# A change to a kernel

A Trainium2 kernel in Tile. Each change is traced through the code before it is run; then its result is given, and at the end why.

## The inputs

From the reference program:

~~~python
D_MODEL = 1024
BATCH = 1
SEQ = 512
DEPTH = 1
N_MIXERS = 4
QBLOCK = 128
NORM_EPS = 1e-6
NEG_BIG = -1e30
F32 = jnp.float32
DA_HEADS = 8
DA_HEAD_DIM = 64
DA_IN_WIDTH = 3 * DA_HEADS * 2 * DA_HEAD_DIM
NSA_HEADS = 16
NSA_KV_GROUPS = 2
NSA_HEAD_DIM = 64
NSA_QBLOCK = 64
CMP_BLOCK = 32
CMP_STRIDE = 16
CMP_HIDDEN = 256
SEL_BLOCK = 64
N_SELECT = 8
WINDOW = 512
NSA_IN_WIDTH = NSA_HEADS * NSA_HEAD_DIM + 6 * NSA_KV_GROUPS * NSA_HEAD_DIM + 3 * NSA_HEADS
GDN_HEADS = 8
GDN_HEAD_DIM = 128
GDN_CHUNK = 64
GDN_IN_WIDTH = 4 * GDN_HEADS * GDN_HEAD_DIM + 2 * GDN_HEADS
CONV_WIDTH = 4
LRU_WIDTH = D_MODEL
LRU_BLOCKS = 4
LRU_C = 8.0
N_GROUPS = 4
EXPERTS_PER_GROUP = 4
N_EXPERTS = N_GROUPS * EXPERTS_PER_GROUP
TOP_K_IN_GROUP = 2
D_EXPERT = 512
CTX_LEN = 256
GRID_W = 64
F_WIDTH = D_MODEL // 2
F_GROUPS = 4
F_GROUP_DIM = F_WIDTH // F_GROUPS
HEAD_DIM = 64
NA_WIDTH = D_MODEL - F_WIDTH
NA_HEADS = NA_WIDTH // HEAD_DIM
MIX_WIDTH = F_WIDTH + NA_WIDTH
WIN_ROWS_MAX = 8
def setup_inputs(seed=0):
    out = dict(first_inputs(seed))
    for name, value in second_inputs(seed + 1).items():
        if name != "x":
            out[name + "_2"] = value
    return out
def setup_inputs(seed=0):
    import zlib
    import numpy as np
    out = dict(_drawn_inputs(seed))
    spreads = {}
    factors = {'norm_ffn': 2.993,
     'da_q_norm': 4.668,
     'da_k_norm': 3.983,
     'da_lambda_q1': 2.874,
     'da_lambda_k2': 7.724,
     'da_subln': 3.412,
     'moe_b_group': 4.564,
     'moe_b_router': 8.0,
     'ctx_2': 2.855,
     'norm_g_2': 7.559,
     'b_ada_2': 3.702,
     'q_norm_g_2': 8.0,
     'k_norm_g_2': 8.0,
     'rel_bias_2': 40.174}
    for name, (base, spread) in spreads.items():
        noise = np.random.default_rng([zlib.crc32(name.encode()), seed]).standard_normal(out[name].shape)
        drawn = base * np.exp(spread * noise) if base else spread * noise
        out[name] = jnp.asarray(drawn.astype(out[name].dtype))
    for name, factor in factors.items():
        out[name] = (out[name] * factor).astype(out[name].dtype)
    return out
~~~

## The kernel

This version passes the check below. Parts that the changes do not touch are left out, as marked.

~~~python
import math
from contextlib import ExitStack
import numpy as np
import concourse.bass as bass
import concourse.tile as tile
from concourse import mybir
from concourse._compat import with_exitstack
F16 = mybir.dt.float16
F32 = mybir.dt.float32
I32 = mybir.dt.int32
AF = mybir.ActivationFunctionType
ALU = mybir.AluOpType
AX = mybir.AxisListType
PSUM = bass.MemoryType.PSUM
DRAM = bass.MemoryType.DRAM
P = 128
T = 512
D = 1024
NT = 4
KD = 8
EPS = 1e-6
NEG = -1e30
SW = 256.0
NE = 16
CAP = 96
NHALF = 257
def _table(items):
    t, n = {}, 0
    for name, w in items:
        t[name] = (n, n + w)
        n += w
    return t, n
COLS, NSMALL = _table((("qg", 1), ("kg", 1), ("subln", 1), ("g2", 8), ("cx", 8), ("cc", 8),
                       ("bada", 24), ("lam", 256), ("rb", 20), ("wr", 160), ("gffn", 8)))
CC, NCST = _table((("ident", 128), ("tri", 128), ("iota", CAP), ("lt4", 16), ("rc", 20), ("e96", NE), ("sel", 2),
                   ("hs", 8), ("gqs", 8), ("gks", 8)))
MASTER0 = 256.0
def _consts():
    c = np.zeros((P, NCST), np.float32)
    def put(name, a):
        c[:, CC[name][0]:CC[name][1]] = np.broadcast_to(np.asarray(a, np.float32), (P, CC[name][1] - CC[name][0]))
# ... lines 42 to 57 left out
    put("rc", np.concatenate([3.0 - np.arange(4), np.tile(1.0 - np.arange(4), 4)]))
# ... lines 59 to 77 left out
def _window(rel):
    q = np.arange(P)
    k = np.arange(256)
    dr = k[None, :] % 8 - q[:, None] % 8 + 7
    dc = np.clip(k[None, :] // 8 - 8 - q[:, None] // 8, -15, 15) + 15
    return rel[:, dr, dc].transpose(1, 0, 2).reshape(P, 8 * 256)
@with_exitstack
def block_kernel(ctx: ExitStack, tc: tile.TileContext, a, out, dbg=None):
    nc = tc.nc
    const = ctx.enter_context(tc.tile_pool(name="const", bufs=1))
    big = ctx.enter_context(tc.tile_pool(name="big", bufs=1))
    wk = ctx.enter_context(tc.tile_pool(name="wk", bufs=1))
    tiny = ctx.enter_context(tc.tile_pool(name="tiny", bufs=3))
    psm = ctx.enter_context(tc.tile_pool(name="psm", bufs=3, space=PSUM))
    pst = ctx.enter_context(tc.tile_pool(name="pst", bufs=2, space=PSUM))
    pss = ctx.enter_context(tc.tile_pool(name="pss", bufs=3, space=PSUM))
    dram = ctx.enter_context(tc.tile_pool(name="dram", bufs=1, space=DRAM))
    def bank(kind, name):
        return {"mm": psm, "tp": pst, "sc": pss}[kind].tile([P, 512], F32, tag=kind, name=name)
    def slot(name, dt=F32):
        t = big.tile([P, 2048], F32, tag="slot", bufs=18, name=name)
        return t if dt == F32 else t.bitcast(dt)
    class View:
        def __init__(self, parts):
            self.parts, self.n = parts, parts[0].shape[1]
        def __getitem__(self, idx):
            k = idx[1]
            if isinstance(k, slice):
                assert (k.stop - 1) // self.n == k.start // self.n
                i = k.start // self.n
                return self.parts[i][(idx[0], slice(k.start - i * self.n, k.stop - i * self.n)) + idx[2:]]
            return self.parts[k // self.n][(idx[0], k % self.n) + idx[2:]]
    def rows(name, n=NT):
        return View([slot(f"{name}{i}").rearrange("p (t d) -> p t d", t=2) for i in range(n // 2)])
    def hl_slots(name):
        ts = [slot(f"{name}{i}", F16).rearrange("p (v k t) -> p v k t", v=2, k=4) for i in range(2)]
        return ts, View([t[:, 0] for t in ts]), View([t[:, 1] for t in ts])
    def w4(name, dt=F32):
        t = wk.tile([P, D], F32, tag="w4", bufs=5, name=name)
        return t if dt == F32 else t.bitcast(dt)
    def w2(name):
        return wk.tile([P, 512], F32, tag="w2", bufs=6, name=name)
    def sqt(name):
        return wk.tile([P, 512], F32, tag="sq", bufs=2, name=name)
    def h15(name):
        return wk.tile([P, 768], F16, tag="h15", bufs=5, name=name)
    def mm(o, lhsT, rhs, start, stop):
        nc.tensor.matmul(o, lhsT=lhsT, rhs=rhs, start=start, stop=stop)
    def mm3(o, lh, ll, rh, rl, first, last):
        mm(o, lh, rh, first, False)
        mm(o, lh, rl, False, False)
        mm(o, ll, rh, False, last)
    def stt(o, in0, sc, in1, op0=ALU.mult, op1=ALU.add):
        return nc.vector.scalar_tensor_tensor(o, in0, sc, in1, op0=op0, op1=op1)
    def hilo(h, l, src, scale=1.0):
        nc.scalar.activation(h, src, AF.Copy, scale=scale)
        if isinstance(scale, float) and scale == 1.0:
            return nc.vector.tensor_tensor(l, src, h, op=ALU.subtract)
        return stt(l, src, scale, h, op1=ALU.subtract)
    x_in = rows("x_in")
    cst = const.tile([P, NCST], F32, name="cst")
    gmixB = w4("gmixB")
    sm = const.tile([P, NSMALL], F32, name="sm")
    def S(name, i=0, n=1):
        lo = COLS[name][0]
        return sm[:, lo + i:lo + i + n]
    def K(name, i=0, n=None):
        lo, hi = CC[name]
        return cst[:, lo + i:(hi if n is None else lo + i + n)]
    ident = K("ident")
    mhalf = const.tile([P, 8], F32, name="mhalf")
    nc.gpsimd.memset(mhalf, -0.5)
    def load(src, name, parts=1, q=None, between=()):
        n = 2048 // src.shape[2]
        ts = [slot(f"{name}{i}") for i in range(-(-src.shape[1] // n))]
        step = max(n // parts, 1)
        for i in range(0, src.shape[1], step):
            w = min(step, src.shape[1] - i)
            o = ts[i // n][:, i % n * src.shape[2]:(i % n + w) * src.shape[2]].rearrange("p (k n) -> p k n", k=w)
            (q or nc.sync).dma_start(o, src[:, i:i + w])
            if i // step < len(between):
                between[i // step]()
        return ts
    def cols(w, c):
        return w[:, c * 512:(c + 1) * 512].rearrange("(k p) n -> p k n", p=P)
    def rsqrt(ss, n, mult, eps, name):
        u = tiny.tile([P, n], F32, tag=f"rs{n}", name=name + "u")
        nc.vector.tensor_scalar(u, ss, mult, eps, op0=ALU.mult, op1=ALU.add)
        r = tiny.tile([P, n], F32, tag=f"rr{n}", name=name + "r")
        nc.gpsimd.tensor_tensor(r, u, mhalf[:, :n], op=ALU.pow)
        return r
    def row_squares(src, name):
        ss = tiny.tile([P, 1], F32, tag="ss", name=name + "ss")
        junk = sqt(name + "j").bitcast(F16)
        nc.scalar.activation(junk, src, AF.Square, accum_out=ss)
        return ss
    def row_rstd(src, name, scale=1.0):
        ss = row_squares(src, name)
        return rsqrt(ss, 1, 1.0 / (D * scale * scale), EPS / (scale * scale), name)
    def transpose_to(o, in_, n=P):
        nc.tensor.transpose(o, in_, ident[:n, :n])
    def flip_half(src, h, l, t, nm, scale, g):
        pt = bank("tp", f"{nm}{t}{g}")
        for k in range(4):
            transpose_to(pt[:, k * P:(k + 1) * P], src[:, (g * 4 + k) * P:(g * 4 + k + 1) * P])
        o = (slice(None), slice(g * 4, g * 4 + 4), slice(t * P, (t + 1) * P))
        hilo(h[o], l[o], pt.rearrange("p (k t) -> p k t", k=4), scale)
    def flip_rows(src, h, l, t, nm, scale):
        for g in range(2):
            flip_half(src, h, l, t, nm, scale, g)
    class Fill:
        def __init__(self, gen, total):
            self.gen, self.total, self.done, self.live = gen, total, 0, True
        def step(self, n=1):
            for _ in range(n):
                if self.live:
                    try:
                        next(self.gen)
                        self.done += 1
                    except StopIteration:
                        self.live = False
        def upto(self, frac):
            while self.live and self.done < frac * self.total:
                self.step()
        def drain(self):
            while self.live:
                self.step()
    def run_all(*gens):
        for g in gens:
            for _ in g:
                pass
    class Weights:
        def __init__(self, src, name, scale=SW, parts=1, q=None, between=(), pool=()):
            self.r = load(src, name, parts, q, between)
            self.s = []
            self.name, self.scale, self.pool, self.i = name, scale, pool, 0
            self.pieces = 2 * len(self.r)
# ... lines 215 to 230 left out
        def w(self):
            self.piece(self.pieces)
            return [View([t[:, v].rearrange("p (k n) -> p k n", n=512) for t in self.s]) for v in range(2)]
    DQ = 1.0 / (64.0 * SW)
    def heads_norm(ps, o, name, desc):
        sq = sqt(name + "sq")
        nc.scalar.activation(sq, ps, AF.Square)
        ss = tiny.tile([P, 8], F32, tag="ss8", name=name + "ss8")
        nc.vector.reduce_sum(ss, sq.rearrange("p (h d) -> p h d", d=64), axis=AX.X)
        r = rsqrt(ss, 8, 1.0 / 64, EPS / (desc * desc), name)
        return lambda: nc.vector.tensor_tensor(o.rearrange("p (h d) -> p h d", d=64), ps.rearrange("p (h d) -> p h d", d=64),
                                               r[:, :, None].to_broadcast([P, 8, 64]), op=ALU.mult)
    def pairs_T(nats, gain, th, tl, name):
        n = len(nats) * P
        for j in range(4):
            pt = bank("tp", f"{name}p{j}")
            for t, nat in enumerate(nats):
                transpose_to(pt[:, t * P:(t + 1) * P], nat[:, j * P:(j + 1) * P])
            hilo(th[:, j, :n], tl[:, j, :n], pt[:, :n], gain(j))
            yield
    def project(ah, al, t, w, name, kk=range(KD), every=KD, dense=False, then=()):
        ps = bank("sc" if dense and (t + dense) % 2 == 0 else "mm", name)
        s = slice(t * P, (t + 1) * P)
        for i, k in enumerate(kk):
            mm3(ps, ah[:, k, s], al[:, k, s], w[0][:, k, :], w[1][:, k, :], k == kk[0], k == kk[-1])
            if i % every == every - 1 and k != kk[-1]:
                yield
                while then:
                    then.pop()()
        return ps
    def turn(norm, nat, s, o, row=None):
        def go():
            norm()
            if row is not None:
                v = nat.rearrange("p (h d) -> p h d", d=64)
                nc.vector.tensor_tensor(v, v, row[:, None, :].to_broadcast([P, 8, 64]), op=ALU.mult)
            hilo(s[:, :512], s[:, 512:], nat, 64.0 if row is None else 1.0)
            nc.sync.dma_start_transpose(o, s)
        return go
# ... lines 270 to 291 left out
    def proj_plain(ah, al, n, w, evac, nm, nxt, every, late, dense=False):
        for t in range(n):
            ps = yield from project(ah, al, t, w.w, f"{nm}{t}", every=every, dense=dense)
            if t == 0 and late:
                yield from late.pop()
            evac(t, ps)
            if nxt:
                nxt.piece(-(-4 // n))
            yield
    _, hTh, hTl = hl_slots("hT")
    W = {}
    start = ExitStack()
    start.enter_context(tc.manual_schedule())
    def load_x(t):
        nc.sync.dma_start(x_in[:, t, :], a["x"][t * P:(t + 1) * P, :])
# ... lines 307 to 314 left out
    def x_scale(t):
        rs0[t] = row_rstd(x_in[:, t, :], f"n{t}")
    def x_norm(t):
        stt(x_in[:, t, :], x_in[:, t, :], rs0[t], gmixB, op1=ALU.mult)
    def x_flip(t, g):
        flip_half(x_in[:, t, :], hTh, hTl, t, "hp", 64.0, g)
    def q0_part(t, p):
        if p == 0:
            q0ps[t] = bank("sc" if t == 3 else "mm", f"q0{t}")
        w = W["q0"].s[p // 2].rearrange("p v (k n) -> p v k n", n=512)
        ts = slice(t * P, (t + 1) * P)
        for k in (2 * p, 2 * p + 1):
            mm3(q0ps[t], hTh[:, k, ts], hTl[:, k, ts], w[:, 0, k % 4, :], w[:, 1, k % 4, :], k == 0, k == KD - 1)
    def x_half(t):
        x_flip(t, 0)
        x_flip(t, 1)
# ... lines 331 to 359 left out
    lp = const.tile([P, 2], F32, name="lp")
# ... lines 361 to 364 left out
    csil = const.tile([P, KD, 32], F32, name="csil")
# ... lines 366 to 368 left out
    le = const.tile([P, 2], F32, name="le")
    nc.scalar.activation(le, lp, AF.Exp)
    lam = const.tile([P, 1], F32, name="lam")
    lt = const.tile([P, 1], F32, name="lt")
    nc.vector.tensor_sub(lt, le[:, 0:1], le[:, 1:2])
    nc.vector.tensor_scalar(lam, lt, 0.2, -1.0, op0=ALU.add, op1=ALU.mult)
    gq = const.tile([P, 8], F32, name="gq")
    gk = const.tile([P, 8], F32, name="gk")
# ... lines 377 to 380 left out
    wog = const.tile([P, 1], F32, name="wog")
    nc.vector.tensor_scalar_mul(wog, S("subln"), 0.8 * SW)
    tri = const.tile([P, P], F16, name="tri")
    nc.vector.tensor_copy(tri, K("tri"))
    ones = const.tile([P, P], F16, name="ones")
    nc.gpsimd.memset(ones, 1.0)
    misc = const.tile([P, 1152], F32, tag="misc", name="misc_a")
    master = misc[:, :512]
    nc.gpsimd.dma_start(master, a["master"])
    wrg = S("wr", 0, 160).rearrange("p (k n) -> p k n", k=KD)
    stt(wrg, wrg, 1.0 / 64.0, S("gffn", 0, 8)[:, :, None].to_broadcast([P, KD, 20]), op1=ALU.mult)
    start.close()
    vx = [slot(f"v{hf}", F16).rearrange("p (v t n) -> p v t n", v=2, t=NT) for hf in range(2)]
    QK = [None, None]
    def proj_qkv(hf, every, nxt):
# ... lines 396 to 399 left out
        yield from proj_heads(hTh, hTl, NT, W[f"q{hf}"], lambda j: gq[:, hf * 4 + j:hf * 4 + j + 1], qk[0], qk[1], DQ,
                              f"q{hf}", W[f"k{hf}"], every, late, None if hf else q0ps, not hf)
        if hf == 0:
            W["q1"] = Weights(cols(a["da_w_in"], 1), "wq1")
        yield from proj_heads(hTh, hTl, NT, W[f"k{hf}"], lambda j: gk[:, hf * 4 + j:hf * 4 + j + 1], qk[2], qk[3], DQ,
                              f"k{hf}", W[f"v{hf}"], every, late, None, 0 if hf else 2,
                              turned=QK[1][1].rearrange("p v j t -> p (v j) t") if hf else None)
        if hf == 0:
            W["k1"] = Weights(cols(a["da_w_in"], 3), "wk1")
        def evac(t, ps):
            hilo(vh[:, t, :], vl[:, t, :], ps, 1.0 / SW)
        yield from proj_plain(hTh, hTl, NT, W[f"v{hf}"], evac, f"v{hf}", nxt, every, late, not hf)
    def qkslot(hf):
        QK[hf] = [slot(f"{x}k{hf}", F16).rearrange("p (v j t) -> p v j t", v=2, j=4) for x in "qk"]
    def attention(hf, fill, last=None):
# ... lines 415 to 420 left out
        def scores(h, i):
            n = P * (i + 1)
            nm = f"{hf * 4 + h}{i}"
            pscs = [bank("sc", f"s{nm}{c}") for c in range(2)]
            for step in range(3):
                for c in range(2):
                    r = slice(c * 64, c * 64 + 64)
                    A = (qh, qh, ql)[step]
                    B = (kh, kl, kh)[step]
                    mm(pscs[c][:, :n], A[r, h, i * P:(i + 1) * P], B[r, h, :n], step == 0, step == 2)
            st[h, i] = pscs
        def soft1(h, i):
# ... lines 433 to 436 left out
            if i == 0:
                sums_h[h] = tiny.tile([P, 2, 4], F32, tag="sums", name="sums" + nm)
            sums = sums_h[h]
            pex = []
            for c, ps in enumerate(st[h, i]):
                z = w2(f"z{nm}{c}")
                mx = tiny.tile([P, 1], F32, tag="mx", name=f"mx{nm}{c}")
# ... lines 444 to 448 left out
        def soft2(h, i):
            n = P * (i + 1)
            nm = f"{hf * 4 + h}{i}"
            pex, sums = st[h, i], sums_h[h]
            rho = tiny.tile([P, 1], F32, tag="rho", name="rho" + nm)
            nc.vector.reciprocal(rho, sums[:, 1, i:i + 1])
            nc.vector.tensor_scalar(rho, rho, sums[:, 0, i:i + 1], lam, op0=ALU.mult, op1=ALU.mult)
            stt(pex[0][:, :n], pex[1][:, :n], rho, pex[0][:, :n])
            st[h, i] = pex[0]
        def flip(h, i):
            n = P * (i + 1)
            nm = f"{hf * 4 + h}{i}"
            pd = st[h, i]
            pt = bank("tp", "pt" + nm)
            for b in range(i + 1):
                transpose_to(pt[:, b * P:(b + 1) * P], pd[:, b * P:(b + 1) * P])
            pth, ptl = h15("pth" + nm), h15("ptl" + nm)
            hilo(pth[:, :n], ptl[:, :n], pt[:, :n], 256.0)
            st[h, i] = (pth, ptl)
        def values(h, i):
            if i == 0:
                pos[h] = bank("mm", f"o{hf * 4 + h}")
            pth, ptl = st.pop((h, i))
            hs = slice(h * P, (h + 1) * P)
            for b in range(i + 1):
                bs = slice(b * P, (b + 1) * P)
                mm3(pos[h][:, i * P:(i + 1) * P], pth[:, bs], ptl[:, bs], vh[:, b, hs], vl[:, b, hs], b == 0, b == i)
        def norm_o(h):
# ... lines 477 to 480 left out
            ss = tiny.tile([P, 4], F32, tag="oss", name=f"oss{head}")
            nc.vector.reduce_sum(ss, sq.rearrange("p (h d) -> p h d", d=P), axis=AX.X)
            ep = tiny.tile([P, 4], F32, tag="oep", name=f"oep{head}")
            s0 = sums_h[h][:, 0, :]
            stt(ep, s0, EPS * 128.0 * 16384.0 ** 2, s0, op1=ALU.mult)
            nc.vector.tensor_tensor(ss, ss, ep, op=ALU.add)
            r = rsqrt(ss, 4, 65536.0 / (128.0 * 16384.0 ** 2), 0.0, f"or{head}")
            pos[h] = (po, r)
        def scale_o(h):
            head = hf * 4 + h
            po, r = pos[h]
            on = w2(f"on{head}")
            nc.vector.tensor_tensor(on.rearrange("p (h d) -> p h d", d=P), po.rearrange("p (h d) -> p h d", d=P),
                                    r[:, :, None].to_broadcast([P, 4, P]), op=ALU.mult)
            pos[h] = on
        def flip_o(h):
            head = hf * 4 + h
            on = pos.pop(h)
            pt = bank("tp", f"ot{head}")
            for i in range(NT):
                transpose_to(pt[:, i * P:(i + 1) * P], on[:, i * P:(i + 1) * P])
            hilo(oTh[:, head, :].rearrange("p (c r) -> p c r", r=8), oTl[:, head, :].rearrange("p (c r) -> p c r", r=8),
                 pt.rearrange("p (r c) -> p c r", r=8))
        n = len(steps)
        for s in range(n + 4):
# ... lines 506 to 526 left out
    mod = const.tile([P, 24, 2], F32, name="mod")
    aff = const.tile([P, 2, KD], F32, name="aff")
    def modulation(n):
# ... lines 530 to 536 left out
        ar = sqt(f"ar{n}")
        nc.scalar.activation(ar, ps, AF.Copy)
        yield
        mp = bank("sc", f"modp{n}")
# ... lines 541 to 545 left out
    def modulated():
        ada = {n: modulation(n) for n in range(4)}
        order = (2, 3, 0, 1)
        for n in order[:2]:
            next(ada[n])
        for i in range(4):
            yield from ada[order[i]]
            if i + 2 < 4:
                next(ada[order[i + 2]])
            if i == 3:
                for v in range(2):
                    stt(aff[:, v, :], mod[:, 8:16, v], 1.0, S("g2", 0, 8), op0=ALU.add, op1=ALU.mult)
    qkslot(0)
    side = Fill(modulated(), 12)
# ... lines 560 to 564 left out
    def both():
        for i, _ in enumerate(proj_qkv(1, 2, None)):
            if i % 4 == 0:
                side.step()
            yield
# ... lines 570 to 572 left out
    XP = rows("XP")
    yps = {}
    def out_part(t, c, half, kk):
        if kk[0] == 0:
            yps[t, c] = bank("sc" if half and c else "mm", f"y{half}{t}{c}")
        s = slice(t * P, (t + 1) * P)
        wh, wl = ws[half].w
        for k in kk:
            mm3(yps[t, c], oTh[:, half * 4 + k, s], oTl[:, half * 4 + k, s], wh[:, 2 * k + c, :], wl[:, 2 * k + c, :], k == 0, k == 3)
    def out_add(t, c):
        cs = slice(c * 512, (c + 1) * 512)
        stt(XP[:, t, cs], yps[t, c], 1.0 / (64.0 * SW), XP[:, t, cs])
    def out_rows(t, c, half):
        out_part(t, c, half, [0, 1])
        if half == 0:
            yield
        out_part(t, c, half, [2, 3])
        out_add(t, c)
        yield
    def spread(col, o, nm):
        for c in range(2):
            ps = bank("mm", f"{nm}{c}")
            for q in range(4):
                mm(ps[:, q * P:(q + 1) * P], col(c * 4 + q).to_broadcast([P, P]), ident, True, True)
            nc.scalar.activation(o[:, c * 512:(c + 1) * 512], ps, AF.Copy)
            yield
    def wout(i):
        return Weights(a["da_w_out"][i * 512:(i + 1) * 512].rearrange("(k p) n -> p k n", p=P), f"wo{i}", wog)
    EW = []
    POOLED = {(0, 0): range(4), (0, 1): (0, 1), (0, 2): (3,)}
    def ahead(limit, q=None):
        while len(EW) < 3 * NE and sum(w.i < w.pieces for w in EW) < limit:
            e, j = divmod(len(EW), 3)
            nm = ("w_gate", "w_up", "w_down")[j]
            EW.append(Weights(a[nm][e].rearrange("(k p) n -> p k n", p=P), f"{nm}{e}", q=q, pool=POOLED.get((e, j), ())))
    def behind():
        xp = a["x"].rearrange("(r c) d -> c r d", r=8)
        for t in range(NT):
            nc.sync.dma_start(XP[:, t, :], xp[16 * t:16 * t + 16])
        ws.append(wout(1))
        for i in range(8):
            yield from out_rows(i // 2, i % 2, 0)
            if i >= 4:
                ws[1].piece(1)
    ws.append(wout(0))
    ws[0].piece(4)
    def split(i, n=1):
        for i in range(i, i + n):
            EW[i // 4].piece()
    def early(i):
        if i == 0:
            ahead(3)
        split((0, 2, 4)[i], (2, 2, 1)[i])
        if i < 2:
            out_part(i, 0, 1, [0, 1, 2])
            out_part(i, 1, 1, [0, 1, 2])
        else:
            out_part(2, 1, 1, [0, 1, 2])
    def behind1():
        for i, _ in enumerate(behind()):
            if i % 1 == 0:
                side.step()
            yield
        side.drain()
    attention(1, Fill(behind1(), 16), early)
    gates = {n: View([t.rearrange("p (k n) -> p k n", k=4) for t in load(cols(a["w_ada"], n), f"ada{n}")]) for n in (4, 5)}
    gp, gr, gm = {}, {}, {}
    def gates_mm(n):
        gp[n] = bank("sc", f"adap{n}")
        for k in range(KD):
            j = k % 4
            mm(gp[n][32 * j:32 * j + 32, :], csil[:, k, :], gates[n][:, k, :], k < 4, k >= 4)
    def gates_rows(n):
        gr[n] = sqt(f"ar{n}")
        nc.scalar.activation(gr[n], gp[n], AF.Copy)
    def gates_cols(n):
        gm[n] = bank("sc", f"modp{n}")
        for q in range(4):
            mm(gm[n][:, q * 2:q * 2 + 2], gr[n][:, q * P:(q + 1) * P], K("sel"), True, True)
    def gates_add(n):
        nc.vector.tensor_tensor(mod[:, n * 4:n * 4 + 4, :], gm[n][:, :8].rearrange("p (n v) -> p n v", v=2),
                                S("bada", n * 4, 4)[:, :, None].to_broadcast([P, 4, 2]), op=ALU.add)
    gainB = w4("gainB")
    nc.gpsimd.dma_start(gainB, a["norm_ffn"].partition_broadcast(P))
    XSh = const.tile([P, NT * D], F16, tag="late", name="XSh").rearrange("p (t d) -> p t d", t=NT)
    XS = [[XSh[:, t, :], w2(f"XSl{t}").bitcast(F16)] for t in range(NT)]
    y_d = dram.tile([NE * CAP, D], F32, name="y_d")
    x1_d = dram.tile([T, D], F32, name="x1_d")
    gx_d = dram.tile([1, D], F32, name="gx_d")
    x2_d = dram.tile([T, D], F32, name="x2_d")
    lgp = bank("mm", "lgp")
    xTs = {}
    rs = {}
    def row_norm(t):
        nc.scalar.dma_start(x1_d[t * P:(t + 1) * P, :], XP[:, t, :])
        rs[t] = row_rstd(XP[:, t, :], f"m{t}", 64.0)
    xg = {}
    def gained(t):
        xg[t] = w4(f"xs{t}")
        nc.vector.tensor_tensor(xg[t], XP[:, t, :], gainB, op=ALU.mult)
    def split_rows(t):
        nc.scalar.activation(XS[t][0], xg[t], AF.Copy, scale=rs[t])
        stt(XS[t][1], xg[t], rs[t], XS[t][0], op1=ALU.subtract)
    def scaled_rows(t):
        xs = w4(f"xs{t}")
        stt(xs, XP[:, t, :], rs[t], gainB, op1=ALU.mult)
        nc.scalar.activation(XS[t][0], xs, AF.Copy)
        nc.gpsimd.tensor_tensor(XS[t][1], xs, XS[t][0], op=ALU.subtract)
    def flip_x(t, g):
        if g == 0:
            xTs[t] = w4(f"xT{t}").rearrange("p (k t) -> p k t", k=KD)
        pt = bank("tp", f"xTp{t}{g}")
        for k in range(4):
            transpose_to(pt[:, k * P:(k + 1) * P], XP[:, t, (g * 4 + k) * P:(g * 4 + k + 1) * P])
        o, i = xTs[t][:, g * 4:g * 4 + 4, :], pt.rearrange("p (k t) -> p k t", k=4)
        if g == 0:
            nc.scalar.activation(o, i, AF.Copy)
        else:
            nc.vector.tensor_copy(o, i)
    lgq = {}
    def last_logits():
        lgq[0] = bank("sc", "lgq")
        return lgq[0][:, :20]
    def logits(t):
        o = lgp[:, t * 20:(t + 1) * 20] if t < NT - 1 else last_logits()
        for k in range(KD):
            mm(o, xTs[t][:, k, :], wrg[:, k, :], k == 0, k == KD - 1)
    route = ExitStack()
    route.enter_context(tc.manual_schedule())
    def out_rest(t, c):
        out_part(t, c, 1, [3] if t < 2 or (t, c) == (2, 1) else range(4))
        out_add(t, c)
    if dbg == "x1":
        for t in range(NT):
            out_rest(t, 0)
            out_rest(t, 1)
            nc.sync.dma_start(out[t * P:(t + 1) * P, :], XP[:, t, :])
        return
    mk = const.tile([P, 1152], F32, tag="misc", name="misc_m")
    off = [0]
    def t3(shape, dt=F32):
        n = int(np.prod(shape))
        v = mk[:, off[0]:off[0] + n]
        off[0] += n
        if dt != F32:
            v = v.bitcast(dt)[:, :n]
        if len(shape) > 1:
            names = "abcd"[:len(shape)]
            v = v.rearrange(f"p ({' '.join(names)}) -> p {' '.join(names)}", **{c: s for c, s in zip(names, shape)})
        return v
    lg = t3([4, 20])
    def biased(t):
        stt(lg[:, t, :], lgp[:, t * 20:(t + 1) * 20] if t < NT - 1 else lgq[0][:, :20], rs[t], S("rb", 0, 20))
    R = t3([4, 5, 4])
    A16 = t3([4, NE], F16)
    ge, df = h15("ge").rearrange("p (x n) -> p x n", x=2)[:, 0, :320], h15("df")[:, :400]
    ge = ge.rearrange("p (n e f) -> p n e f", e=4, f=4)
    df = df.rearrange("p (n e f) -> p n e f", e=4, f=5)
    nc.vector.tensor_copy(df[:, :, :, 4].rearrange("p (t b) e -> p t (b e)", b=5), K("rc")[:, None, :].to_broadcast([P, 4, 20]))
    def best(o, t, r, op):
        stt(o.rearrange("p (b e) -> p b e", b=4), R[:, t, 1:], r, R[:, t, 0][:, :, None].to_broadcast([P, 4, 4]), op0=op, op1=ALU.is_gt)
    def ranks(lo, hi):
        n = slice(lo * 5, hi * 5)
        w = (hi - lo) * 5
        v = lg[:, lo:hi].rearrange("p t (b e) -> p (t b) e", e=4)
        g = ge[:, n]
        nc.vector.tensor_tensor(g, v[:, :, None, :].to_broadcast([P, w, 4, 4]), v[:, :, :, None].to_broadcast([P, w, 4, 4]),
                                op=ALU.is_ge)
        nc.vector.tensor_tensor(g, g, K("lt4").rearrange("p (e f) -> p e f", e=4)[:, None].to_broadcast([P, w, 4, 4]), op=ALU.mult)
        nc.vector.tensor_tensor(df[:, n, :, :4], g, g.rearrange("p n e f -> p n f e"), op=ALU.subtract)
        nc.vector.reduce_sum(R[:, lo:hi].rearrange("p t b e -> p (t b) e"), df[:, n], axis=AX.X)
        for t in range(lo, hi):
            best(A16[:, t], t, 0.0, ALU.is_lt)
    out_rest(0, 0)
    out_rest(0, 1)
    row_norm(0)
    out_rest(1, 0)
    out_rest(1, 1)
    out_rest(2, 1)
    flip_x(0, 0)
    flip_x(0, 1)
    row_norm(1)
    out_rest(2, 0)
    scaled_rows(0)
    logits(0)
    flip_x(1, 0)
    flip_x(1, 1)
    row_norm(2)
    split(5)
    out_rest(3, 0)
    scaled_rows(1)
    logits(1)
    biased(0)
    flip_x(2, 0)
    flip_x(2, 1)
    out_part(3, 1, 1, range(4))
    scaled_rows(2)
    biased(1)
    out_add(3, 1)
    row_norm(3)
    gained(3)
    logits(2)
    flip_x(3, 0)
    flip_x(3, 1)
    biased(2)
    ranks(0, 3)
    gates_mm(4)
    logits(3)
    gates_mm(5)
    split_rows(3)
    gates_rows(4)
    biased(3)
    ranks(3, 4)
    ahead(5)
    pk = bank("sc", "pk")
    for t in range(NT):
        if t == NT - 1:
            gates_rows(5)
            gates_cols(4)
            gates_cols(5)
        o = pk[:, t * NE:(t + 1) * NE]
        mm(o, tri, A16[:, t, :], True, t == 0)
        for u in range(t):
            mm(o, ones, A16[:, u, :], False, u == t - 1)
    for t in range(NT):
        mm(pk[:, 64:64 + NE], ones, A16[:, t, :], t == 0, t == NT - 1)
    rkp = pk[:, :64].rearrange("p (t e) -> p t e", t=4)
    rkm = t3([4, NE])
    stt(rkm, A16, -4096.0, rkp)
    SE = {}
    def chosen(se, rank):
        nc.vector.tensor_tensor(se, rank.to_broadcast([P, 4, CAP]), K("iota")[:, None, :].to_broadcast([P, 4, CAP]),
                                op=ALU.is_equal)
    def slots_of(e):
        SE[e] = h15(f"se{e}")[:, :4 * CAP].rearrange("p (t c) -> p t c", t=4)
        chosen(SE[e], rkm[:, :, e:e + 1])
    def picked(pt, se, g):
        for k in range(4):
            ds_ = slice((g * 4 + k) * P, (g * 4 + k + 1) * P)
            for t in range(NT):
                for v in range(2):
                    mm(pt[:, k * CAP:(k + 1) * CAP], XS[t][v][:, ds_], se[:, t, :], t + v == 0, t + v == NT)
    DG = 1.0 / (64.0 * SW)
    HS = 16.0
    W4 = 4 * CAP
    xgs, ht, psg = {}, {}, {}
    def pick(e):
        h, l = h15(f"xgh{e}"), h15(f"xgl{e}")
        for g in range(2):
            pt = bank("tp", f"xgp{e}{g}")
            picked(pt, SE[e], g)
            last = hilo(h[:, g * W4:(g + 1) * W4], l[:, g * W4:(g + 1) * W4], pt[:, :W4])
        xgs[e] = [v.rearrange("p (k t) -> p k t", k=KD) for v in (h, l)]
        return last
    def hidden(e, j, nxt):
        wh, wl = EW[3 * e + j].w
        h, l = xgs[e]
        ps = bank("mm", f"gu{j}_{e}")
        for m in range(4):
            ms = slice(m * P, (m + 1) * P)
            o = ps[:, m * CAP:(m + 1) * CAP]
            for k in range(KD):
                mm(o, wh[:, k, ms], h[:, k, :], k == 0, False)
                mm(o, wh[:, k, ms], l[:, k, :], False, False)
                mm(o, wl[:, k, ms], h[:, k, :], False, k == KD - 1)
            if nxt:
                nxt.piece()
        psg[e, j] = ps
    def silu(e):
        sg = w2(f"sg{e}")
        nc.scalar.activation(sg[:, :W4], psg[e, 0][:, :W4], AF.Silu, scale=DG)
        ht[e] = sg
    def gated(e):
        sg = ht[e]
        stt(sg[:, :W4], psg[e, 1][:, :W4], DG * HS, sg[:, :W4], op1=ALU.mult)
        hx = h15(f"hx{e}")
        hilo(hx[:, :W4], hx[:, W4:], sg[:, :W4])
        ht[e] = hx
    def down(e, nxt):
        hh, hl = ht[e][:, :W4], ht[e][:, W4:]
        wh, wl = EW[3 * e + 2].w
        y = w4(f"y{e}")
        for c in range(2):
            ps = bank("sc", f"yp{e}{c}")
            for f in range(4):
                fs = slice(f * CAP, (f + 1) * CAP)
                mm3(ps[:CAP, :], hh[:, fs], hl[:, fs], wh[:, 2 * f + c, :], wl[:, 2 * f + c, :], f == 0, f == 3)
            if nxt:
                nxt.piece(2)
            cs = slice(c * 512, (c + 1) * 512)
            nc.scalar.activation(y[:CAP, cs], ps[:CAP, :], AF.Copy, scale=1.0 / (HS * SW))
        nc.gpsimd.dma_start(y_d[e * CAP:(e + 1) * CAP, :], y[:CAP, :])
    slots_of(0)
    split(6, 2)
    routed = pick(0)
    split(8, 4)
    route.close()
    rest = ExitStack()
    rest.enter_context(tc.issue_after(routed.ins))
    slots_of(1)
    gates_add(4)
    gates_add(5)
    lgg = lg[:, :, 0:4]
    mg = t3([4])
    nc.vector.reduce_max(mg, lgg, axis=AX.X)
    OH = t3([2, 4, NE])
    pp = t3([2, 4, NE])
    m12 = t3([2, 4])
    for j in range(2):
        for t in range(NT):
            best(OH[:, j, t], t, j - 2.0, ALU.is_equal)
    nc.vector.tensor_tensor(pp, OH, lg[:, None, :, 4:].to_broadcast([P, 2, 4, NE]), op=ALU.mult)
    nc.vector.reduce_sum(m12, pp, axis=AX.X)
    ex = t3([4, 4])
    nc.vector.tensor_tensor(ex, lgg, mg[:, :, None].to_broadcast([P, 4, 4]), op=ALU.subtract)
    nc.scalar.activation(ex, ex, AF.Exp)
    gate = t3([4])
    nc.vector.reduce_sum(gate, ex, axis=AX.X)
    nc.vector.reciprocal(gate, gate)
    wt = t3([2, 4])
# ... lines 893 to 911 left out
    posi = t3([2, 4], I32)
    stt(posi, rsel, CAP - 1.0, esel, op0=ALU.min)
    wmain = t3([2, 4])
    stt(wmain, rsel, float(CAP), wt, op0=ALU.is_lt, op1=ALU.mult)
    rest.close()
    for e in range(NE - 2):
# ... lines 918 to 923 left out
        if e > 0:
            down(e - 1, nxt)
        else:
            nxt.piece(4)
        ahead(5)
# ... lines 929 to 951 left out
    XP = rows("XQ")
    for t in range(NT):
        nc.sync.dma_start(XP[:, t, :], x1_d[t * P:(t + 1) * P, :])
    css = [row_squares(crow[t], f"cn{t}") for t in range(2)]
    hidden(e, 1, None)
# ... lines 957 to 964 left out
    with tc.If(most > CAP):
        rj, w16, tmp = t3([4, NE]), t3([4, NE]), t3([4, NE])
        nc.vector.tensor_copy(rj, rkm)
        for j in range(2):
            nc.vector.tensor_tensor(w16 if j == 0 else tmp, OH[:, j], wt[:, j, :, None].to_broadcast([P, 4, NE]), op=ALU.mult)
        nc.vector.tensor_tensor(w16, w16, tmp, op=ALU.add)
        y2_d = dram.tile([CAP, D], F32, name="y2_d")
        rr, rw, ri = t3([4]), t3([4]), t3([4], I32)
        with tc.For_i(1, (T + CAP - 1) // CAP, 1):
            nc.vector.tensor_scalar(rj, rj, -float(CAP), None, op0=ALU.add)
            with tc.For_i(0, NE, 1) as e:
                se = h15("xse")[:, :W4].rearrange("p (t c) -> p t c", t=4)
                chosen(se, rj[:, :, 0:1])
                xgT = w4("xxgT")[:, :KD * CAP].rearrange("p (k t) -> p k t", k=KD)
                for g in range(2):
                    pt = bank("tp", f"xxgp{g}")
                    picked(pt, se, g)
                    nc.vector.tensor_scalar(xgT[:, g * 4:g * 4 + 4, :].rearrange("p k t -> p (k t)"), pt[:, :W4], 1.0 / 64.0,
                                            None, op0=ALU.mult)
                pgu = []
                for j, nm in enumerate(("w_gate", "w_up")):
# ... lines 986 to 988 left out
                    for m in range(4):
                        for k in range(KD):
                            mm(ps[:, m * CAP:(m + 1) * CAP], r[:, k, m * P:(m + 1) * P], xgT[:, k, :], k == 0, k == KD - 1)
                    pgu.append(ps)
                sg = w2("xsg")
                nc.scalar.activation(sg[:, :W4], pgu[0][:, :W4], AF.Silu)
                nc.vector.tensor_tensor(sg[:, :W4], pgu[1][:, :W4], sg[:, :W4], op=ALU.mult)
                r = View([t.rearrange("p (k n) -> p k n", k=2) for t in load(
                    a["w_down"][bass.ds(e, 1)].rearrange("o (k p) n -> p (o k) n", p=P), "xw_down")])
                y = w4("xy")
                for c in range(2):
                    ps = bank("sc", f"xyp{c}")
                    cs = slice(c * 512, (c + 1) * 512)
                    for f in range(4):
                        mm(ps[:CAP, :], sg[:, f * CAP:(f + 1) * CAP], r[:, f, cs], f == 0, f == 3)
                    nc.vector.tensor_copy(y[:CAP, cs], ps[:CAP, :])
                nc.sync.dma_start(y2_d[:, :], y[:CAP, :])
                nc.vector.tensor_scalar(rr, rj[:, :, 0], 4096.0, None, op0=ALU.add)
                nc.vector.tensor_scalar(ri, rr, 0.0, CAP - 1.0, op0=ALU.max, op1=ALU.min)
                stt(rw, rr, 0.0, w16[:, :, 0], op0=ALU.is_ge, op1=ALU.mult)
                stt(rw, rr, float(CAP), rw, op0=ALU.is_lt, op1=ALU.mult)
                for t in range(NT):
                    yg = w4(f"xyg{t}")
                    nc.gpsimd.indirect_dma_start(out=yg[:, :], out_offset=None, in_=y2_d[:, :],
                                                 in_offset=bass.IndirectOffsetOnAxis(ap=ri[:, t:t + 1], axis=0))
                    stt(XP[:, t, :], yg, rw[:, t:t + 1], XP[:, t, :])
                for v in (rj, w16):
                    nc.vector.tensor_copy(tmp, v)
# ... lines 1017 to 1019 left out
    def fetch(t):
        for j in range(2):
            nc.gpsimd.indirect_dma_start(out=yg[j][:, t, :], out_offset=None, in_=y_d[:, :],
                                         in_offset=bass.IndirectOffsetOnAxis(ap=posi[:, j, t:t + 1], axis=0))
    def combined(t):
        for j in range(2):
            stt(XP[:, t, :], yg[j][:, t, :], wmain[:, j, t:t + 1], XP[:, t, :])
    if dbg == "x2":
        tail.close()
        down(NE - 1, None)
        for t in range(NT):
            fetch(t)
            combined(t)
            nc.sync.dma_start(out[t * P:(t + 1) * P, :], XP[:, t, :])
        return
    cnT = const.tile([P, 4096], F16, tag="late", name="cnT")
    cnh, cnl = (cnT[:, i * 2048:(i + 1) * 2048].rearrange("p (k t) -> p k t", k=KD) for i in range(2))
    def context_cols(k):
        pt = bank("tp", f"cnp{k}")
        for t in range(2):
            transpose_to(pt[:, t * P:(t + 1) * P], crow[t][:, k * P:(k + 1) * P])
        u = sqt(f"cnu{k}")[:, :256]
        nc.scalar.activation(u, pt[:, :256], AF.Identity, scale=aff[:, 1, k:k + 1], bias=mod[:, k, 1:2])
        hilo(cnh[:, k, :], cnl[:, k, :], u, 16.0)
    kvc16 = slot("kvc", F16)
# ... lines 1045 to 1049 left out
    def row_scale(t):
        rr[t] = row_rstd(XP[:, t, :], f"xn{t}")
        nc.scalar.dma_start(x2_d[t * P:(t + 1) * P, :], XP[:, t, :])
    def row_affine(t):
        x = w4(f"xr{t}")
        stt(x, XP[:, t, :], rr[t], AB[0], op1=ALU.mult)
        nc.vector.tensor_tensor(x, x, AB[1], op=ALU.add)
        xr[t] = x
    def row_flip(t):
        flip_rows(xr[t], xh, xl, t, "xnp", 16.0)
    def evac_vc(t, ps):
        hilo(vch[:, t, :], vcl[:, t, :], ps, 1.0 / SW)
    late = []
    cps = {}
    def project_c(nm, t, kk=range(KD)):
        if kk[0] == 0:
            cps[nm, t] = bank("sc" if nm == "vc" else "mm", f"{nm}{t}")
        w = W[nm[0]].w
        s = slice(t * P, (t + 1) * P)
        for k in kk:
            mm3(cps[nm, t], cnh[:, k, s], cnl[:, k, s], w[0][:, k, :], w[1][:, k, :], k == 0, k == KD - 1)
    def load_bias(j):
        nb = lc[:, 1024:1536]
        nc.gpsimd.dma_start(nb, a["nbias"][:, j * 512:(j + 1) * 512])
        nc.gpsimd.tensor_scalar(nb, nb, 2048.0, None, op0=ALU.mult)
    for t in range(NT):
        fetch(t)
# ... lines 1077 to 1104 left out
    evac_vc(0, cps["vc", 0])
    cnat = w4("kcnat")
    row_flip(2)
    evac_vc(1, cps["vc", 1])
    kcn = [heads_norm(cps["kc", t], cnat[:, t * 512:(t + 1) * 512], f"kc{t}", D2) for t in range(2)]
    row_flip(3)
    csp = w4("kcsp", F16)
    for t, f in enumerate(kcn):
        turn(f, cnat[:, t * 512:(t + 1) * 512], csp[:, t * 1024:(t + 1) * 1024],
# ... lines 1114 to 1117 left out
    maskb = const.tile([P, 1152], F32, tag="misc", name="misc_b")
    mask = maskb[:, :768]
    nc.sync.dma_start(mask, a["mask"])
    lc = const.tile([P, 2048], F32, tag="late", name="late_b")
    nbm = [lc[:, i * 512:(i + 1) * 512] for i in range(2)]
    for t in nbm:
        nc.gpsimd.memset(t[:, 256:], 0.0)
    load_bias(0)
    tail.close()
    gxc = const.tile([P, KD], F32, name="gxc")
    nc.vector.tensor_scalar(gxc, mod[:, 16:24, 0], 1.0 / (4.0 * SW), None, op0=ALU.mult)
    nc.gpsimd.dma_start(gx_d[0, :].rearrange("(k p) -> p k", p=P), gxc)
    qkx = [slot(f"{x}kx", F16).rearrange("p (v j t) -> p v j t", v=2, j=4) for x in "qk"]
    qxh, qxl, kxh, kxl = (x[:, v] for x in qkx for v in range(2))
    run_all(proj_heads(xh, xl, NT, W["k"], None, None, None, D2, "kx", None, KD, late, None, True,
                       turned=qkx[1].rearrange("p v j t -> p (v j) t")))
    xw = w4("xw", F16).rearrange("p (v k t) -> p v k t", v=2, k=KD)
    for s0, o in ((448, 0), (0, 64)):
        for i in range(2):
            nc.scalar.activation(xw[:, :, 4 * i:4 * i + 4, o:o + 64], xnT[i][:, :, :, s0:s0 + 64], AF.Copy)
    xw = [xw[:, v] for v in range(2)]
    W["ng"] = Weights(cols(a["w_in"], 5), "ngw")
# ... lines 1140 to 1142 left out
    for i, b in enumerate((1, 2, 3, 0)):
        ps = bank("sc" if i % 2 else "mm", f"vx{b}")
        vw = W["v"].w
        for k in range(KD):
            bh, bl = (v[:, k, :] for v in xw) if b == 0 else (v[:, k, 128 * b - 64:128 * b + 64] for v in (xh, xl))
            mm3(ps, bh, bl, vw[0][:, k, :], vw[1][:, k, :], k == 0, k == KD - 1)
        hilo(vxh[:, b, :], vxl[:, b, :], ps, 1.0 / SW)
# ... lines 1150 to 1153 left out
    for t in range(NT):
        s = slice(t * P, (t + 1) * P)
        ps = bank("sc" if t % 2 else "mm", f"ng{t}")
        gw = W["ng"].w
        for k in range(KD):
# ... lines 1159 to 1164 left out
    SC = 1.0 / 65536.0
    def fourier():
        dft = w2("dft")[:, :256]
        nc.gpsimd.dma_start(dft, a["dfg"])
        hilo(dfg[:, 0], dfg[:, 1], dft, 1024.0)
        abh, abl = (w4(f"ab{i}", F16).rearrange("p (s g c) -> p s g c", s=2, g=4) for i in range(2))
# ... lines 1171 to 1220 left out
        nys = const.tile([1, 257], F16, name="nys")
# ... lines 1222 to 1248 left out
        def fouriered(t):
            s = slice(t * P, (t + 1) * P)
            ps = bank("mm", f"fo{t}")
            for g in range(4):
                mm3(ps, yT[:, 0, g, s], yT[:, 1, g, s], f4.w[0][:, g, :], f4.w[1][:, g, :], g == 0, g == 3)
            yield
            fg = fos[t]
            stt(fg[:, 512:], ps, D2, fg[:, :512], op1=ALU.mult)
            src = fg[:, :512].bitcast(F16)
            hilo(src[:, :512], src[:, 512:], fg[:, 512:], 4.0)
            nc.sync.dma_start_transpose(cT[0].rearrange("p v k t -> p (v k) t")[:, :, s], src)
            yield
# ... lines 1261 to 1272 left out
    ISC = 1.0 / 2048.0
    KEYS = [[(0, 448, 64), (64, 0, 192)], [(0, 64, 256)], [(0, 192, 256)], [(0, 320, 192), (192, 0, 64)]]
    VB = [[0, 1], [1, 2], [2, 3], [3, 0]]
    def neighbours(fill):
# ... lines 1277 to 1279 left out
        def scores(j, t):
            pscs = [bank("sc", f"ns{t}{j}{c}") for c in range(2)]
            for (o, s0, n), (bh, bl) in [(x, (kxh, kxl)) for x in KEYS[t]] + [((256, 0, 256), (kch, kcl))]:
                for step in range(3):
                    for c in range(2):
                        r = slice(c * 64, c * 64 + 64)
                        A = (qxh, qxh, qxl)[step]
                        B = (bh, bl, bh)[step]
                        mm(pscs[c][:, o:o + n], A[r, j, t * P:(t + 1) * P], B[r, j, s0:s0 + n], step == 0, step == 2)
            st[j, t] = pscs
        def soft(j, t):
            if t == 0:
# ... lines 1292 to 1294 left out
                pos[j, "s"] = tiny.tile([P, 8], F32, tag="nsum", name=f"nsum{j}")
            sums = pos[j, "s"]
            zs = []
            for c in range(2):
# ... lines 1299 to 1304 left out
                mx = tiny.tile([P, 1], F32, tag="mx", name="mx" + nm)
# ... lines 1306 to 1311 left out
        def flip(j, t):
            for c in range(2):
                src = ring[t % 2][:, 0, c]
                stt(src[:, 512:], st[j, t][c], 256.0, src[:, :512], op1=ALU.subtract)
                nc.sync.dma_start_transpose(ring[t % 2][:, 1, c].rearrange("p (b q) -> p b q", q=P), src)
        def values(j, t):
            if t == 0:
                pos[j] = bank("mm", f"na{j}")
            for c in range(2):
                pth, ptl = (ring[t % 2][:, 1, c, v * 512:(v + 1) * 512] for v in range(2))
                hs = slice((2 * j + c) * 64, (2 * j + c + 1) * 64)
                os_ = slice((2 * t + c) * 64, (2 * t + c + 1) * 64)
                for b in range(4):
                    bs = slice(b * P, (b + 1) * P)
                    vh, vl, vb = (vxh, vxl, VB[t][b]) if b < 2 else (vch, vcl, b - 2)
                    mm3(pos[j][:, os_], pth[:, bs], ptl[:, bs], vh[:, vb, hs], vl[:, vb, hs], b == 0, b == 3)
        def gated_o(j):
            rc = tiny.tile([P, 8], F32, tag="nrc", name=f"nrc{j}")
            nc.vector.reciprocal(rc, pos[j, "s"])
            nc.vector.tensor_scalar(rc, rc, 1.0 / 4096.0, None, op0=ALU.mult)
            on = sqt(f"non{j}")
            nc.vector.tensor_tensor(on.rearrange("p (h d) -> p h d", d=64), pos[j].rearrange("p (h d) -> p h d", d=64),
                                    rc[:, :, None].to_broadcast([P, 8, 64]), op=ALU.mult)
            nc.vector.tensor_tensor(on.rearrange("p (t d) -> p t d", t=4), on.rearrange("p (t d) -> p t d", t=4),
                                    ng[:, :, j * P:(j + 1) * P], op=ALU.mult)
            pos[j] = on
        def flip_o(j):
            pt = bank("tp", f"nT{j}")
            for t in range(NT):
                transpose_to(pt[:, t * P:(t + 1) * P], pos[j][:, t * P:(t + 1) * P])
            hilo(cTh[:, 4 + j, :], cTl[:, 4 + j, :], pt, 4.0)
# ... lines 1343 to 1363 left out
    XP = rows("XR")
# ... lines 1365 to 1389 left out
def host_arrays(i):
# ... lines 1391 to 1393 left out
    parts = {
        "qg": np.tile(f("da_q_norm")[0], 2)[:, None],
        "kg": np.tile(f("da_k_norm")[0], 2)[:, None],
# ... lines 1397 to 1413 left out
def kernel(**inputs):
# ... lines 1415 to 1419 left out
    for n, v in arrays.items():
        aps[n[3:]] = nc.dram_tensor(n, v.shape, mybir.dt.from_np(v.dtype), kind="ExternalInput").ap()
    out = nc.dram_tensor("out", (T, D), F32, kind="ExternalOutput").ap()
# ... lines 1423 to 1427 left out
~~~

## The check

Each version is built for the chip and then run in the instruction-level simulator with its race detector on. The run must end, and the outputs must be finite and agree with the reference within bounds. A version can fail by a data race, a semaphore race, a deadlock, NaN or inf, wrong values, a read of memory that it has not written, or a refusal by the build. The simulator fills memory that was never written with NaN and refuses most reads of bytes that still belong to an earlier tile. Tile gives a tile its slot at its first write; tiles of one tag take their slots in the order in which the code first writes them, while other ready work may be reordered; a deadlock over slots is found when the kernel is built. The race detector takes semaphore waits and drains, with what follows from them, as order. Queue order serves between TensorE's matmuls and transposes, except in the row-tile case below; on another engine it does not order a compute instruction's write after an earlier compute instruction's read, whatever the distance. It also counts as data races, when nothing orders them, two engines on one PSUM bank and 32-partition quadrant, reads included; two matmuls from different row tiles of one tiling mode into one bank and quadrant; and two Pool instructions in which different Q7 cores both read or both write the same 16 partitions, the cores being counted from each operand's start partition. A wait on an engine's compute instruction covers its earlier compute instructions. Most reads of SBUF or PSUM bytes last written under another tensor's name are refused, padding included.

## Change 1, to the kernel above

~~~diff
--- before.py
+++ after.py
@@ -670,14 +670,18 @@
     def gained(t):
         xg[t] = w4(f"xs{t}")
         nc.vector.tensor_tensor(xg[t], XP[:, t, :], gainB, op=ALU.mult)
-    def split_rows(t):
+    def high_rows(t):
         nc.scalar.activation(XS[t][0], xg[t], AF.Copy, scale=rs[t])
+    def low_rows(t):
         stt(XS[t][1], xg[t], rs[t], XS[t][0], op1=ALU.subtract)
     def scaled_rows(t):
-        xs = w4(f"xs{t}")
-        stt(xs, XP[:, t, :], rs[t], gainB, op1=ALU.mult)
-        nc.scalar.activation(XS[t][0], xs, AF.Copy)
-        nc.gpsimd.tensor_tensor(XS[t][1], xs, XS[t][0], op=ALU.subtract)
+        xg[t] = w4(f"xs{t}")
+        stt(xg[t], XP[:, t, :], rs[t], gainB, op1=ALU.mult)
+        if t < 2:
+            halves(t)
+    def halves(t):
+        nc.scalar.activation(XS[t][0], xg[t], AF.Copy)
+        (nc.gpsimd if t == 2 else nc.vector).tensor_tensor(XS[t][1], xg[t], XS[t][0], op=ALU.subtract)
     def flip_x(t, g):
         if g == 0:
             xTs[t] = w4(f"xT{t}").rearrange("p (k t) -> p k t", k=KD)
@@ -743,9 +747,11 @@
         nc.vector.reduce_sum(R[:, lo:hi].rearrange("p t b e -> p (t b) e"), df[:, n], axis=AX.X)
         for t in range(lo, hi):
             best(A16[:, t], t, 0.0, ALU.is_lt)
+    gates_mm(4)
     out_rest(0, 0)
     out_rest(0, 1)
     row_norm(0)
+    gates_rows(4)
     out_rest(1, 0)
     out_rest(1, 1)
     out_rest(2, 1)
@@ -769,27 +775,23 @@
     scaled_rows(2)
     biased(1)
     out_add(3, 1)
+    gained(3)
     row_norm(3)
-    gained(3)
     logits(2)
     flip_x(3, 0)
     flip_x(3, 1)
+    halves(2)
     biased(2)
     ranks(0, 3)
-    gates_mm(4)
     logits(3)
+    gates_cols(4)
     gates_mm(5)
-    split_rows(3)
-    gates_rows(4)
+    high_rows(3)
     biased(3)
     ranks(3, 4)
     ahead(5)
     pk = bank("sc", "pk")
     for t in range(NT):
-        if t == NT - 1:
-            gates_rows(5)
-            gates_cols(4)
-            gates_cols(5)
         o = pk[:, t * NE:(t + 1) * NE]
         mm(o, tri, A16[:, t, :], True, t == 0)
         for u in range(t):
@@ -807,9 +809,9 @@
         SE[e] = h15(f"se{e}")[:, :4 * CAP].rearrange("p (t c) -> p t c", t=4)
         chosen(SE[e], rkm[:, :, e:e + 1])
     def picked(pt, se, g):
-        for k in range(4):
-            ds_ = slice((g * 4 + k) * P, (g * 4 + k + 1) * P)
-            for t in range(NT):
+        for t in range(NT):
+            for k in range(4):
+                ds_ = slice((g * 4 + k) * P, (g * 4 + k + 1) * P)
                 for v in range(2):
                     mm(pt[:, k * CAP:(k + 1) * CAP], XS[t][v][:, ds_], se[:, t, :], t + v == 0, t + v == NT)
     DG = 1.0 / (64.0 * SW)
@@ -863,8 +865,11 @@
             nc.scalar.activation(y[:CAP, cs], ps[:CAP, :], AF.Copy, scale=1.0 / (HS * SW))
         nc.gpsimd.dma_start(y_d[e * CAP:(e + 1) * CAP, :], y[:CAP, :])
     slots_of(0)
+    low_rows(3)
+    gates_rows(5)
     split(6, 2)
     routed = pick(0)
+    gates_cols(5)
     split(8, 4)
     route.close()
     rest = ExitStack()
~~~

### Trace

1. Hunks in order.
 - `split_rows` becomes `high_rows` (Act, XS[t][0]) and `low_rows` (DVE, XS[t][1]). `scaled_rows` now keeps its w4 tile in `xg[t]`. `halves` does the split, on DVE for t 0 and 1 and on Pool for t 2.
 - `gates_mm(4)` moves ahead of `out_rest(0, 0)`: PSUM tag "sc", csil, gates[4]. `gates_rows(4)` moves behind `row_norm(0)`: tag "sq".
 - `gained(3)` comes before `row_norm(3)`. `halves(2)` follows `flip_x(3, 1)`. `gates_cols(4)` follows `logits(3)`. `high_rows(3)` replaces the joint split. The three gate calls leave the pk loop.
 - `picked` swaps its k and t loops: one "tp" bank, four column ranges of 96.
 - `low_rows(3)` and `gates_rows(5)` follow `slots_of(0)`. `gates_cols(5)` follows `pick(0)`.

2. Split of rows. For t = 0 and 1, `xg[t]` is written by `stt`, read by Act, then read by DVE with XS[t][0]. All operands are SBUF, and XS[t][1] keeps its [128, 1024] F16 shape. For t = 2 the Pool subtract takes SBUF operands only, which Pool may access. For t = 3, `gained(3)` reads XP[:, 3], and `out_add(3, 1)` stands before it. `high_rows(3)` needs rs[3], which `row_norm(3)` has produced earlier in the text. `low_rows(3)` stands before `pick(0)`, the first reader of XS[3][1]. Every byte has its writer before its reader.

3. Tag "w4", 5 slots. Around `flip_x(3, 0)` the live tiles are xs2 (until `halves(2)`), xg3 and xT3; gainB ends with `gained(3)` and xT2 with `logits(2)`, both placed before. That is three of five, so this tag does not block.

4. Tag "sq", 2 slots. ar4 is now live from `gates_rows(4)` to `gates_cols(4)`, and the junk tiles of `row_norm(1)`, `row_norm(2)` and `row_norm(3)` come between. One slot stays for them, each released after its Square, if slots come from a free pool. That count suffices.

5. Tag "sc", 3 slots (`pss`, bufs=3). Which tiles are live when `gates_mm(4)` first writes gp[4]? `out_part` opens `bank("sc" if half and c else "mm", ...)` when kk[0] is 0. The callback `early` runs:
 - i = 0: `out_part(0, 1, 1, [0, 1, 2])`, half 1 and c 1, so "sc": y101.
 - i = 1: `out_part(1, 1, 1, [0, 1, 2])`, "sc": y111.
 - i = 2: `out_part(2, 1, 1, [0, 1, 2])`, "sc": y121.
 The call sites of `early` are in the left-out part of `attention`. But `out_rest` passes `[3] if t < 2 or (t, c) == (2, 1)`, which reads yps[t, c] without opening a bank, so all three must already be open.

6. Does anything close one of the three before the route block? Each has only k = 0, 1, 2 summed. Its last matmul (k = 3) and its `out_add` come only from `out_rest(0, 1)`, `out_rest(1, 1)` and `out_rest(2, 1)`. All three sc slots are therefore held at the start of the block.

7. In the old order the first new sc bank in the block is y131 from `out_part(3, 1, 1, range(4))`, after all three releases. gp[4] came later still. In the new order `gates_mm(4)` is the first TensorE work in the block, and its first matmul writes `gp[4][32 * j:...]`, the fourth sc tile. It needs a release of y101, y111 or y121. The earliest, y101, needs the k = 3 matmuls of `out_rest(0, 1)`, which stand behind `gates_mm(4)` on the same engine.

8. Could other ready work pass ahead of it? Outside a manual block `out_rest(0, 1)` could be taken first and the slot would come free. Here `route.enter_context(tc.manual_schedule())` was entered before, and `route.close()` comes after `pick(0)`, so the block keeps the written order. The Trainium skill's TensorE page has matmuls starting and completing in program order, with only weight loads pulled ahead, so the hardware does not get round it either. The chain is gp[4] waits for a slot, the slot waits for `out_add(0, 1)`, that waits for a matmul queued behind gp[4]: a cycle.

9. Rest of the sc order, were the first knot absent: gp4, y131, lgq, gm4, gp5, pk, gm5. At gp5 the live ones are lgq, gm4 and gp5. pk comes after `biased(3)` has freed lgq. gm5 comes after `gates_rows(5)` has freed gp5. gm4 and gm5 last until `gates_add`, before any `down`. No further knot.

10. `picked`, loops swapped. The start flag is `t + v == 0`. At t = 0: k = 0 starts at columns 0:96 and v = 1 adds. Then k = 1 starts at 96:192 in the same bank, over all 128 partitions. The Trainium skill's PSUM page says such a first matmul clears the written bits of the whole 2 KiB bank on the quadrants it writes, data untouched. So k = 1, 2 and 3 each clear the earlier ranges' bits.

11. At t = 1, k = 0, v = 0, start False: the bits of 0:96 are clear, so the product overwrites the t = 0 sum; k = 1 and k = 2 do likewise. Only k = 3 keeps its t = 0 part, its bits having been set last. At t = 3 the sums for k = 0, 1 and 2 hold tokens 128 to 511 only. On a chip experts would get zeros for most features of the first 128 tokens: finite, wrong values. The old order finished each k before starting the next.

12. Ranking. The sc cycle of steps 5 to 8 is met when the kernel is built, before any value exists. The lost partial sums of step 11 would show only in a run. The one reliance is that the manual block holds TensorE to the written order. The forecast is a deadlock over the sc slots, with the fault of steps 10 and 11 as the second candidate.

Verdict before the run: it deadlocks (chance of passing: 3 in 100).

### Result

The version deadlocked.

~~~text
DeadlockException: Deadlock detected!
Tile adap4_2810 (needed by I-2811, InstMatmult from kernel.py::125) is waiting for a slot of tag 'sc' of pool 'pss' (bufs=3); all of that tag's slots are held by y101_2724, y111_2753, y121_2767.
Tile w_up10_3052 (needed by I-3054, InstDMACopy from kernel.py::157) is waiting for a slot of tag 'slot' of pool 'big' (bufs=18); all of that tag's slots are held by XP0_1910, XP1_1911, ada40_2784, ada41_2785, ada50_2788, ada51_2789, oT1_740, w_down00_2703, w_down01_2704, w_gate0s0_2707, w_gate0s1_2736, w_gate10_3048, w_gate11_3049, w_up00_2699, w_up01_2700, w_up0s0_2763, wo1s0_2393, wo1s1_2608.
If the tiles on a line above must be live at the same time, raise bufs= for their tag or give some of them another tag.
  line 1428, in kernel: with tile.TileContext(nc) as tc:
~~~

## Trying a fix

Steps 5 to 8 found it: adap4_2810 is gp[4], and y101_2724, y111_2753 and y121_2767 hold all three sc slots. w_up10_3052 is likely a follow-on. Steps 10 and 11 found a second fault, the start flags in `picked`; both are mended.

~~~diff
--- before.py
+++ after.py
@@ -748,7 +748,7 @@
         for t in range(lo, hi):
             best(A16[:, t], t, 0.0, ALU.is_lt)
-    gates_mm(4)
     out_rest(0, 0)
     out_rest(0, 1)
+    gates_mm(4)
     row_norm(0)
     gates_rows(4)
@@ -814,5 +814,5 @@
                 ds_ = slice((g * 4 + k) * P, (g * 4 + k + 1) * P)
                 for v in range(2):
-                    mm(pt[:, k * CAP:(k + 1) * CAP], XS[t][v][:, ds_], se[:, t, :], t + v == 0, t + v == NT)
+                    mm(pt[:, k * CAP:(k + 1) * CAP], XS[t][v][:, ds_], se[:, t, :], t + v + k == 0, t + v == NT)
     DG = 1.0 / (64.0 * SW)
     HS = 16.0
~~~

`out_add(0, 1)` now frees y101 before gp[4] is first written, and `gates_rows(4)` frees gp[4] in turn; later sc tiles peak at three. In `picked` one start clears the bank's bits, so the first products of k = 1 to 3 overwrite and later ones add. The risks are a simulator that dislikes a column range opened without its own start, and ar4 holding one of two sq slots. Both look small. Chance of passing: 84 in 100.

The patched version stopped with an error in the simulator.

~~~text
RuntimeError: I-3115: start=False matmul into xgp00_3088 outside an open accumulation group in that PSUM bank (none started, already stopped, or the data belongs to another group): missing start=True?
~~~

### A second try, on top of the first

The run shows the deadlock gone: the build ended and xgp00_3088, the "tp" bank of `pick(0)`, was reached. The first try's patch of `picked` fell short. With t outside, t = 0 runs k = 0, v = 0 with start True over columns 0:96, then v = 1. Next comes k = 1, v = 0 over 96:192 with start False. That is likely I-3115: the simulator counts no open group for that range. A start on each range is no cure, since each clears the bits of the sums that t = 1 to 3 must still extend. One bank therefore cannot hold four interleaved groups here. Each k must be finished before the next starts, so k goes outside again with `t + v == 0`. Only the loop swap, the fault itself, is undone; the moved gates and row splits stay. The overflow branch calls the same `picked` and is mended too.

~~~diff
--- before.py
+++ after.py
@@ -810,9 +810,9 @@
         chosen(SE[e], rkm[:, :, e:e + 1])
     def picked(pt, se, g):
-        for t in range(NT):
-            for k in range(4):
-                ds_ = slice((g * 4 + k) * P, (g * 4 + k + 1) * P)
+        for k in range(4):
+            ds_ = slice((g * 4 + k) * P, (g * 4 + k + 1) * P)
+            for t in range(NT):
                 for v in range(2):
-                    mm(pt[:, k * CAP:(k + 1) * CAP], XS[t][v][:, ds_], se[:, t, :], t + v + k == 0, t + v == NT)
+                    mm(pt[:, k * CAP:(k + 1) * CAP], XS[t][v][:, ds_], se[:, t, :], t + v == 0, t + v == NT)
     DG = 1.0 / (64.0 * SW)
     HS = 16.0
~~~

Each range of 96 columns now gets one start and seven additions, then its stop, before the next start clears the bank's bits; finished data stays. `low_rows(3)` still precedes `pick(0)`, so every operand has its writer. The build has already accepted the slots, and this reorder adds no tile. What remains is a race or a wrong value later in the run, past I-3115, from the moved splits or gates, which the trace does not suggest. Chance of passing: 93 in 100.

The patched version passed the check.

The patch passed the check and cures both faults, but it was not run on a chip. It gives up the loop swap, so the first range waits for `low_rows(3)`. Try 2's "One bank therefore cannot hold four interleaved groups here" is false, as is "Each k must be finished before the next starts". The message says "in that PSUM bank", not in that range. Nor is I-3115 the product of k = 1 at t = 0. If the numbers run on from the tile's 3088, one per matmul, the first product is I-3089 and I-3115 is the 27th, k = 1 at t = 3, v = 0. Try 1 kept the stop `t + v == NT`, which k = 0 met before k = 1 had run its t = 3 products.

## Why change 1 failed

A slot wait inside a manually ordered block, on an engine whose order the block fixes, can end only through a release that needs no work written behind the waiting instruction in that block on the same engine. The rule comes from the build's message and `tc.manual_schedule()`. Before the change, all three `out_add` calls for the open banks stood ahead of `gates_mm(4)`.

A second rule governs `picked`, and no run tested it. On the chip a start clears the written bits of the whole bank on the quadrants it writes, so a later range's start loses an unfinished sum. The old loops finished each range first.

The simulator's refusal of the first try adds its own rule, inferred from the message and the instruction's number: here, where every product writes all 128 partitions, it counts one open group in the bank, and a stop closes it. With one start, k = 0 stopped at t = 3, v = 1, and k = 1 at t = 3, v = 0 then came with start False. By that rule a single stop on the bank's last product, k = 3 at t = 3, v = 1, would have kept the swapped loops. The Trainium skill's PSUM page gives the stop flag no observable effect on hardware and allows one start for groups on disjoint columns, so this refusal concerns the check's group count, not the sums.

On a chip. The build stops while the instructions are being ordered, so no program exists and nothing reaches a chip.

The trace in hindsight. The forecast was right about the deadlock. Steps 5 to 7 decided it, and step 5 closed the gap over the unseen call sites of `early` from `out_rest`, which passes `[3]`. Step 8 took from the name `manual_schedule` that the order is held, and the message bears it out. The trace did not foresee the second wait, on tag "slot", which was gone once the gates were moved. The fault of steps 10 and 11 was never run as written: the first try changed its start flag and left its stop flag, and the patched version restores the loops. The first try's forecast named as a risk a range opened without its own start. By the instruction's number those openings were accepted, and what it missed was the stop that closes the bank's group too early.

To carry over. When a first write to a pooled PSUM tile moves earlier inside a manually ordered block, count the tiles of its tag left open before the block, and check that a release does not depend on work written behind it on the same engine. When loops over column ranges of one bank are swapped, check that a later start does not clear the bits of an unfinished range, and, where one start serves all the ranges, that the stop flag falls on the bank's last product, which the check asks for and the sums do not.
